# A change to a kernel

A Trainium2 kernel in Tile for eight cores. Each change is traced through the code before it is run; then its result is given, and at the end why.

## The inputs

From the reference program:

~~~python
D_MODEL = 1024
BATCH = 1
SEQ = 2048
DEPTH = 1
CHUNK = 64
N_HEADS_TOTAL = 16
HEAD_DIM = D_MODEL // N_HEADS_TOTAL
N_HEADS_A = 4
LEFT_CHUNKS = 8
BAND = (LEFT_CHUNKS + 1) * CHUNK
MAX_REL = 128
N_HEADS_B = 4
Q_BLOCK = 128
N_HEADS_C = 8
DECAY_LORA = D_MODEL // 16
AAA_LORA = D_MODEL // 16
GATE_LORA = D_MODEL // 8
WIDTH_A = N_HEADS_A * HEAD_DIM
WIDTH_B = N_HEADS_B * HEAD_DIM
WIDTH_C = N_HEADS_C * HEAD_DIM
MIX_WIDTH = WIDTH_A + WIDTH_B + WIDTH_C
COLS_A = 3 * WIDTH_A
COLS_B = 3 * WIDTH_B + N_HEADS_B
COLS_C = 3 * WIDTH_C + DECAY_LORA + AAA_LORA + GATE_LORA
IN_COLS = COLS_A + COLS_B + COLS_C
C_SPLITS = [int(s) for s in np.cumsum([WIDTH_C, WIDTH_C, WIDTH_C, DECAY_LORA, AAA_LORA])]
D_FF = ((8 * D_MODEL // 3 + 127) // 128) * 128
CONV_W = 3
RMS_EPS = 1e-6
LNX_EPS = 64e-5
NEG_INF = -1e30
kernel_name = "hybrid_chunked_fox_rwkv7_convglu"
_drawn_inputs = setup_float32
def setup_float32(seed: int = 0) -> dict:
    key = jax.random.key(0)
    ks = iter(jax.random.split(key, 32))
    nrm = lambda shape, s: jax.random.normal(next(ks), shape, jnp.float32) * s
    L = DEPTH
    return {
        "x": jax.random.normal(next(ks), (BATCH, SEQ, D_MODEL), jnp.float32),
        "mix_norm_g": 1.0 + nrm((L, D_MODEL), 0.02),
        "w_in": nrm((L, D_MODEL, IN_COLS), D_MODEL ** -0.5),
        "q_norm_a": 1.0 + nrm((L, HEAD_DIM), 0.02),
        "k_norm_a": 1.0 + nrm((L, HEAD_DIM), 0.02),
        "rel_bias": nrm((L, N_HEADS_A, 2 * MAX_REL + 1), 0.5),
        "q_norm_b": 1.0 + nrm((L, HEAD_DIM), 0.02),
        "k_norm_b": 1.0 + nrm((L, HEAD_DIM), 0.02),
        "forget_bias": 3.0 + nrm((L, N_HEADS_B), 0.5),
        "shift_mu": jax.random.uniform(next(ks), (L, COLS_C), jnp.float32),
        "w0": -2.0 + nrm((L, WIDTH_C), 0.5),
        "w2": nrm((L, DECAY_LORA, WIDTH_C), 0.5 * DECAY_LORA ** -0.5),
        "a0": nrm((L, WIDTH_C), 0.1),
        "a2": nrm((L, AAA_LORA, WIDTH_C), AAA_LORA ** -0.5),
        "g2": nrm((L, GATE_LORA, WIDTH_C), GATE_LORA ** -0.5),
        "k_k": 0.85 + nrm((L, N_HEADS_C, HEAD_DIM), 0.05),
        "k_a": 1.0 + nrm((L, N_HEADS_C, HEAD_DIM), 0.05),
        "r_k": nrm((L, N_HEADS_C, HEAD_DIM), 0.1),
        "lnx_g": 1.0 + nrm((L, WIDTH_C), 0.02),
        "lnx_b": nrm((L, WIDTH_C), 0.02),
        "w_out": nrm((L, MIX_WIDTH, D_MODEL), MIX_WIDTH ** -0.5),
        "ffn_norm_g": 1.0 + nrm((L, D_MODEL), 0.02),
        "w_up": nrm((L, D_MODEL, 2 * D_FF), D_MODEL ** -0.5),
        "conv_w": nrm((L, CONV_W, D_FF), CONV_W ** -0.5),
        "conv_b": nrm((L, D_FF), 0.02),
        "w_down": nrm((L, D_FF, D_MODEL), D_FF ** -0.5),
    }
def setup_float32(seed=0):
    import zlib
    import numpy as np
    out = dict(_drawn_inputs(seed))
    spreads = {}
    factors = {'mix_norm_g': 3.333,
     'q_norm_a': 8.0,
     'k_norm_a': 8.0,
     'rel_bias': 3.243,
     'q_norm_b': 8.0,
     'k_norm_b': 8.0,
     'w2': 2.832,
     'a0': 3.545,
     'k_k': 7.831,
     'lnx_g': 8.0,
     'lnx_b': 7.6,
     'ffn_norm_g': 3.843,
     'conv_b': 5.876}
    for name, (base, spread) in spreads.items():
        noise = np.random.default_rng([zlib.crc32(name.encode()), seed]).standard_normal(out[name].shape)
        drawn = base * np.exp(spread * noise) if base else spread * noise
        out[name] = __import__('jax').numpy.asarray(drawn.astype(out[name].dtype))
    for name, factor in factors.items():
        out[name] = (out[name] * factor).astype(out[name].dtype)
    return out
def setup_inputs():
    return {k: jnp.asarray(v).astype(jnp.bfloat16) for k, v in setup_float32(0).items()}
~~~

## The kernel

This version passes the check below. Parts that the changes do not touch are left out, as marked.

~~~python
from concourse import mybir
import concourse.bass as bass
from concourse.masks import make_identity
AF = mybir.ActivationFunctionType
OP = mybir.AluOpType
AX = mybir.AxisListType
bf = mybir.dt.bfloat16
f32 = mybir.dt.float32
NEG = -1e30
GROUPS = [list(range(8))]
EIGHT = ("core_a", "core_b", "hbm")
FOUR = ("core_a", "core_b")
def input_shard_spec():
    return {
        "rel_bias": (None, FOUR, None),
        "forget_bias": (None, FOUR),
        "w0": (None, EIGHT),
        "w2": (None, None, EIGHT),
        "a0": (None, EIGHT),
        "a2": (None, None, EIGHT),
        "g2": (None, None, EIGHT),
        "k_k": (None, EIGHT, None),
# ... lines 23 to 27 left out
def kernel(tc, ins, outs):
    nc = tc.nc
    T = 2048
    DC = 1024
# ... lines 32 to 34 left out
    def mm(out, l, r, start=True, stop=True):
        nc.tensor.matmul(out, l, r, start=start, stop=stop)
    x_d = ins["x"][0]
    w_in = ins["w_in"][0]
    mu_d = ins["shift_mu"][0]
    import contextlib
    est = contextlib.ExitStack()
    cst = est.enter_context(tc.sbuf_pool(name="cst", bufs=1))
    big = est.enter_context(tc.sbuf_pool(name="big", bufs=1))
    ps = est.enter_context(tc.psum_pool(name="ps", bufs=1))
    dr = est.enter_context(tc.tile_pool(name="dr", bufs=1, space=bass.MemoryType.DRAM))
    ACT = mybir.EngineType.Activation
    NOSYNC = mybir.DependencyInfo(mybir.DependencyClass.NoSync, mybir.DependencyReason.DATA)
    turn = [0]
    TAGB = {"r": 3, "s": 3, "o": 2}
    def pst(tag=None, dt=f32):
        if tag is None:
            tag = "rsorsors"[turn[0] % 8]
            turn[0] += 1
        return ps.tile([128, 512 if dt == f32 else 1024], dt, tag=tag, name="pst" + tag, bufs=TAGB[tag])
    def at(off, shape, dt, name, bufs=1):
        return big.tile(shape, dt, name=name, tag=name, offset=off, bufs=bufs)
    NF = 22
    FF = 2816
    R1, RO, R2, RD, RX = 0, 45056, 61440, 106496, 151552
    xT = at(0, [128, 8, T + 16], bf, "xT")
    Wrk = at(33024, [128, 8, 128], bf, "Wrk")
# ... lines 62 to 68 left out
    lsh = at(57728, [128, 2, 256], bf, "lsh")
    epsm = at(R2 + 24576, [128, T], bf, "epsm")
    rr = at(R2 + 16384, [128, 1025], bf, "rr")
    wv = w_in.rearrange("(k p) c -> p k c", p=128)
    vrows = cst.tile([11, 128], bf, name="vrows")
    vrows2 = cst.tile([96, 128], bf, name="vrows2")
    grow = cst.tile([8, 128], bf, name="grow")
    lo, hi = slice(0, 64), slice(64, 128)
    def wload(eng, W, dst, width, src):
        eng.dma_start(out=W[:, :, dst:dst + width], in_=wv[:, :, src])
    def xload(h):
        for kt in range(8):
            nc.sync.dma_start(out=xT[:, kt, 16 + 1024 * h:16 + 1024 * h + 1024],
                              in_=x_d[1024 * h:1024 * h + 1024, 128 * kt:128 * kt + 128], transpose=True)
    CB = 1540
    v2 = lambda src: src.unsqueeze(0)
    SP = mybir.EngineType.SP
    with tc.manual_schedule(engines={SP}):
# ... lines 87 to 92 left out
        wload(nc.sync, Wq, 64, 64, bass.ds(hd * 64 + 768, 64))
        nc.sync.dma_start(out=vrows2[0:8, :], in_=ins["ffn_norm_g"][0].rearrange("(k p) -> k p", p=128))
        nc.sync.dma_start(out=vrows2[8:74, :], in_=ins["conv_w"][0].rearrange("i (k p) -> (i k) p", p=128))
        nc.sync.dma_start(out=vrows2[74:96, :], in_=ins["conv_b"][0].rearrange("(k p) -> k p", p=128))
    gd = nc.gpsimd.dma_start
    DVE = mybir.EngineType.DVE
    PE = mybir.EngineType.PE
    POOL = mybir.EngineType.Pool
    region = contextlib.ExitStack()
    region.enter_context(tc.manual_schedule(engines={ACT, DVE, PE}))
    pool_region = contextlib.ExitStack()
    pool_region.enter_context(tc.manual_schedule(engines={POOL}))
    nc.scalar.dma_start(out=grow[:], in_=ins["mix_norm_g"][0].rearrange("(k p) -> k p", p=128))
    for i, dst in ((0, 0), (1, 64)):
        wload(nc.scalar, Wrk, dst, 64, bass.ds(pid * 64 + (CB + 512 * i), 64))
# ... lines 108 to 112 left out
    ident = cst.tile([128, 128], bf, name="ident")
    make_identity(nc, ident[:])
    for row, s_ in enumerate((mu_d[bass.ds(pid * 64, 64)], mu_d[bass.ds(pid * 64 + 512, 64)], ins["w0"][0], ins["a0"][0],
                              ins["k_k"][0, 0], ins["k_a"][0, 0], ins["r_k"][0, 0])):
        gd(out=vrows[row:row + 1, 0:64], in_=v2(s_))
    gd(out=vrows[7:9, :], in_=mu_d[1536:1792].rearrange("(k p) -> k p", p=128))
    for row, n_ in ((9, "k"), (10, "q")):
        gd(out=vrows[row:row + 1, 0:64], in_=v2(ins[n_ + "_norm_a"][0]))
        gd(out=vrows[row:row + 1, 64:128], in_=v2(ins[n_ + "_norm_b"][0]))
    w2s = cst.tile([128, 64], bf, name="w2s")
    gd(out=w2s[0:64, :], in_=ins["w2"][0])
    gd(out=w2s[64:128, :], in_=ins["a2"][0])
    omr = cst.tile([128, 64], bf, name="omr")
    fb = cst.tile([128, 1], bf, name="fb")
    fbf = cst.tile([128, 1], f32, name="fbf")
    rows = cst.tile([128, 3, 64], bf, name="rows")
    g2s = cst.tile([128, 64], bf, name="g2s")
    tabr = at(RD + 12416, [1, 768], bf, "tabr")
    ext = dr.tile([1, 768], bf, name="ext")
    lev = {}
    def level_masks(ns):
      for n in ns:
          m = cst.tile([128, 128], bf, name=f"lev{n}")
          h = n // 2
          nc.gpsimd.memset(m[:], 0.0)
          v = m[:].rearrange("p (a b) -> p a b", b=n)
          nc.gpsimd.memset(v[:, :, 0:h], 1.0)
          nc.gpsimd.affine_select(out=v, in_=v, compare_op=OP.is_ge, fill=0.0, base=-h, pattern=[[-n, 128 // n], [0, n]], channel_multiplier=1)
          nc.gpsimd.affine_select(out=v, in_=v, compare_op=OP.is_ge, fill=0.0, base=n - 1, pattern=[[n, 128 // n], [0, n]], channel_multiplier=-1)
          nc.gpsimd.tensor_tensor(m[:], m[:], ident[:], op=OP.add)
          lev[n] = m
    nc.vector.memset(xT[:, :, 0:16], 0.0)
    ones = cst.tile([128, 128], bf, name="ones")
    nc.vector.memset(ones[:], 1.0)
    onef = cst.tile([128, 128], f32, name="onef")
    nc.vector.memset(onef[:], 1.0)
    epsb = cst.tile([128, 4], f32, name="epsb")
    nc.vector.memset(epsb[:, 0:1], 64e-5)
    nc.vector.memset(epsb[:, 1:2], 1e-6)
    blk = cst.tile([128, 128], bf, name="blk")
# ... lines 153 to 155 left out
    vf = cst.tile([128, 115], f32, name="vf")
    vo = cst.tile([128, 16], f32, name="vo")
    rkv = cst.tile([128, 2], bf, name="rkv")
    nc.vector.memset(rkv[:], 0.0)
    def fold(W, act=False):
        for kt in range(8):
            if act:
                nc.scalar.activation(W[:, kt, :], W[:, kt, :], AF.Copy, scale=vf[:, kt:kt + 1])
            else:
                nc.vector.tensor_scalar(W[:, kt, :], W[:, kt, :], vf[:, kt:kt + 1], None, op0=OP.mult)
    rTs = [cst.tile([128, 4], f32, name=f"rT{i}") for i in range(4)]
    for t_ in (rr, kr):
        nc.vector.memset(t_[:, 0:1], 0.0)
    nc.vector.memset(rinv[:, 0:1], 1.0)
# ... lines 170 to 176 left out
    XO, PO, DO = RX + 22592, RX + 26688, RX + 29760
    vt = at(RX + 30592, [128, 16, 64], bf, "vt")
    rs = at(RX + 32640, [128, 1024], bf, "rs")
    ks = at(RX + 34688, [128, 1024], bf, "ks")
    rk = at(RX + 36736, [128, 1024], bf, "rk")
    was = at(RD + 14336, [128, T], bf, "was")
    fz = cst.tile([128, 16], f32, name="fz")
    xres = cst.tile([128, 8, 258], bf, name="xres")
    def proj(out, W, c0, rhs_of):
        for kt in range(8):
            mm(out, W[:, kt, c0:c0 + 128], rhs_of(kt), start=(kt == 0), stop=(kt == 7))
    def shift(dst, src, mcol, n0, n1):
        nc.vector.tensor_scalar(dst[:, n0:n1], src[:, 1 + n0:1 + n1], vo[:, mcol - 8:mcol - 7], None, op0=OP.mult)
        nc.vector.scalar_tensor_tensor(dst[:, n0:n1], src[:, n0:n1], vf[:, mcol:mcol + 1], dst[:, n0:n1], op0=OP.mult, op1=OP.add)
    def evac_rk(tb, prk, what=None):
        c0 = 512 * tb
        rb = rinv[:, 1 + c0:513 + c0]
        hf, o = tb // 2, (tb % 2) * 512
        if what in (None, 0):
            nc.vector.tensor_tensor(kr[64 * hf:64 * hf + 64, 1 + o:513 + o], prk[64:128, :], rb[64:128, :], op=OP.mult)
        if what in (None, 1):
            nc.vector.tensor_tensor(rr[64 * hf:64 * hf + 64, 1 + o:513 + o], prk[0:64, :], rb[0:64, :], op=OP.mult)
        if tb == 1:
            nc.vector.tensor_copy(kr[64:128, 0:1], kr[0:64, 1024:1025])
            nc.vector.tensor_copy(rr[64:128, 0:1], rr[0:64, 1024:1025])
    def rinv_of(tb, pp):
        c0 = 512 * tb
        nc.scalar.activation(rinv[:, 1 + c0:513 + c0], pp[:], AF.Ln, scale=1.0 / 1024, bias=epsb[:, 1:2])
        nc.scalar.activation(rinv[:, 1 + c0:513 + c0], rinv[:, 1 + c0:513 + c0], AF.Exp, scale=-0.5)
    def epsm_of(tb, pp):
        nc.vector.tensor_scalar(epsm[:, 512 * tb:512 * tb + 512], pp[:], 1e-6 / 1024, 1e-12, op0=OP.mult, op1=OP.add)
    def rT_of(tb):
        c0 = 512 * tb
        for j in range(4):
            nc.sync.dma_start(out=rTs[tb][:, j:j + 1], in_=rinv[0:1, 1 + c0 + 128 * j:129 + c0 + 128 * j].unsqueeze(2))
    def values(tt):
        pv = pst("s")
        for kt in range(8):
            mm(pv[:, 0:193], xT[:, kt, 16 + 128 * tt:144 + 128 * tt], Wv[:, kt, :], start=(kt == 0), stop=(kt == 7))
        sc = rTs[tt // 4][:, tt % 4:tt % 4 + 1]
        nc.scalar.activation(vt[:, tt, :], pv[:, 0:64], AF.Copy, scale=sc)
        nc.scalar.activation(vAB[:, tt, :, 0:64], pv[:, 64:192].rearrange("p (a b) -> p a b", b=64), AF.Copy, scale=sc)
        nc.scalar.activation(fz[:, tt:tt + 1], pv[:, 192:193], AF.Copy, scale=sc)
    def square(xq, h, kt):
        xs = xT[:, kt, 16 + 1024 * h:1040 + 1024 * h]
        if kt in (0, 2, 4, 6, 7):
            nc.vector.tensor_tensor(xq[:, kt, :], xs, xs, op=OP.mult)
        else:
            nc.scalar.activation(xq[:, kt, :], xs, AF.Square)
    def ss_mm(pp, xq, kt, i):
        mm(pp[:], ones[:], xq[:, kt, 512 * i:512 * i + 512], start=(kt == 0), stop=(kt == 7))
    def rk_mm(pp, kt, tb):
        mm(pp[:], Wrk[:, kt, :], xT[:, kt, 16 + 512 * tb:528 + 512 * tb], start=(kt == 0), stop=(kt == 7))
    def lora_mm():
        pw = [pst("r"), pst("s")]
        for i in range(2):
            proj(pw[i][:, 0:257], Wl, 128 * i, lambda kt: xT[:, kt, bass.ds(pid * 256 + 15, 257)])
        return pw
    def lora(pw):
        ro = rinv[:, bass.ds(pid * 256, 257)]
        for i in range(2):
            nc.vector.tensor_tensor(lown[:, i, :], pw[i][:, 0:257], ro, op=OP.mult)
            nc.vector.tensor_scalar(lsh[:, i, :], lown[:, i, 1:257], vo[:, 7 + i:8 + i], None, op0=OP.mult)
            nc.vector.scalar_tensor_tensor(lsh[:, i, :], lown[:, i, 0:256], vf[:, 15 + i:16 + i], lsh[:, i, :], op0=OP.mult, op1=OP.add)
            if i == 0:
                nc.scalar.activation(lsh[0:64, 0, :], lsh[0:64, 0, :], AF.Tanh)
            else:
                nc.scalar.activation(lsh[:, 1, :], lsh[:, 1, :], AF.Sigmoid)
    def share():
        dst = [t_[:].rearrange("p (r c) -> p r c", r=8) for t_ in (was, gls)]
        with tc.collective(replica_groups=GROUPS, shared_outs=dst, sems=2) as cc:
            n_ = [cc.remote_dma_broadcast_einops(dst[i], lsh[:, i, :], remote_sem=cc.sems[i], repeat="R p c -> S p R c") for i in range(2)]
            for i in range(2):
                cc.wait_inc(cc.sems[i], n_[i], acquire=[dst[i]])
    ld = at(RD + 18432, [128, 8, 129], f32, "ld")
    av = at(RD + 22560, [128, 8, 128], bf, "av")
    def gates(q):
        pz = pst("r" if q == 0 else "s")
        pa_ = pst("s")
        for hf in range(2):
            cc0 = 1024 * hf + 512 * q
            mm(pz[64 * hf:64 * hf + 64, :], w2s[0:64, :], was[0:64, cc0:cc0 + 512])
            mm(pa_[64 * hf:64 * hf + 64, :], w2s[64:128, :], was[64:128, cc0:cc0 + 512])
        nc.scalar.activation(ld[:, 4 * q:4 * q + 4, 1:129], pz[:].rearrange("p (a b) -> p a b", b=128), AF.Sigmoid, bias=vf[:, 10:11])
        nc.scalar.activation(av[:, 4 * q:4 * q + 4, :], pa_[:].rearrange("p (a b) -> p a b", b=128), AF.Sigmoid, bias=vf[:, 11:12])
    def norm_sq(pp):
        sq = at(R2 + 36864, [128, 512], bf, "sq", bufs=4)
        nc.scalar.activation(sq[:], pp[:], AF.Square)
        return sq
    def norm_mm(sq, eps_ap, tag):
        p2 = pst(tag)
        mm(p2[:], blk[:], sq[:], start=True, stop=False)
        if len(eps_ap.shape) == 4:
            eps_ap = eps_ap.rearrange("p i o t -> p i (o t)")
            mm(p2[:].rearrange("p (i t) -> p i t", t=128), blk[:], eps_ap, start=False, stop=True)
        else:
            mm(p2[:], blk[:], eps_ap, start=False, stop=True)
        return p2
    def norm_fa(p2):
        fa = at(R2 + 32768, [128, 512], f32, "fa", bufs=2)
        nc.scalar.activation(fa[:], p2[:], AF.Ln, scale=1.0 / 64)
        nc.scalar.activation(fa[:], fa[:], AF.Exp, scale=-0.5)
        return fa
    def norm_out(pp, fa, gcol, dstA, dstB):
        nc.vector.scalar_tensor_tensor(dstA, pp[0:64, :], vf[0:64, gcol:gcol + 1], fa[0:64, :], op0=OP.mult, op1=OP.mult)
        nc.vector.scalar_tensor_tensor(dstB, pp[64:128, :], vf[64:128, gcol:gcol + 1], fa[64:128, :], op0=OP.mult, op1=OP.mult)
    def k_mm(tb, tag="r"):
        pk = pst(tag)
        proj(pk[:], Wk, 0, lambda kt: xT[:, kt, 16 + 512 * tb:528 + 512 * tb])
        return pk
    def k_eps(tb):
        return epsm[:, 512 * tb:512 * tb + 512]
    def q_eps(j):
        return epsm[:].rearrange("p (i two t) -> p i two t", two=2, t=128)[:, 4 * j:4 * j + 4, bass.ds(par, 1), :]
    def k_out(tb, pk, fa):
        norm_out(pk, fa, 17, kA[0:64, 512 * tb:512 * tb + 512], kB[0:64, 512 * tb:512 * tb + 512])
    def q_mm(j, tag):
        pq = pst(tag)
        own = xT[:, :, 16:16 + T].rearrange("p k (i two t) -> p k i two t", two=2, t=128)
        for kt in range(8):
            mm(pq[:].rearrange("p (i t) -> p i t", t=128), Wq[:, kt, :],
               own[:, kt, 4 * j:4 * j + 4, bass.ds(par, 1), :].rearrange("p i o t -> p i (o t)"), start=(kt == 0), stop=(kt == 7))
        return pq
    def q_out(j, pq, fa):
        norm_out(pq, fa, 18, qA[0:64, 512 * j:512 * j + 512], qB[0:64, 512 * j:512 * j + 512])
    m0 = at(RD + 24640, [128, 4, 129], f32, "m0")
    cl = at(RD + 26720, [128, 8, 129], f32, "cl")
    E5 = float(-0.6065306597126334)
    cm = cst.tile([128, 8], f32, name="cm")
    P = at(RD + 30848, [128, 8, 129], bf, "P")
# ... lines 307 to 310 left out
    AR = at(RD, [128, 8, 2, 128], bf, "AR")
    Bt = at(RD + 4096, [128, 8, 128], bf, "Bt")
    Kt = at(RD + 6144, [128, 8, 128], bf, "Kt")
    V = at(RD + 8192, [128, 16, 64], bf, "V")
    Sp = at(RD + 10240, [64, 17, 64], bf, "Sp")
    Vc = at(RX + 38784, [128, 16, 64], bf, "Vc")
    vm = cst.tile([128, 16], f32, name="vm")
    bon = cst.tile([128, 16], f32, name="bon")
    vs1 = at(R2 + 28672, [128, 16, 64], bf, "vs1")
    vs2 = at(R2 + 30720, [128, 16, 64], bf, "vs2")
    def vmix(q):
        sl = slice(8 * q, 8 * q + 8)
        nc.gpsimd.tensor_tensor(vs1[:, sl, :], vt[:, sl, :], omr[:].unsqueeze(1).to_broadcast([128, 8, 64]), op=OP.mult)
        nc.gpsimd.tensor_tensor(vs2[:, sl, :], vt[:, sl, :], rows[:, 0:1, :].to_broadcast([128, 8, 64]), op=OP.mult)
    def vshift(q):
        vq = V[:, 8 * q:8 * q + 8, :]
        sl = slice(8 * q, 8 * q + 8)
        pv = pst("s")
        sl = slice(8 * q, 8 * q + 8)
        fl = lambda t_: t_.rearrange("p a b -> p (a b)")
        mm(pv[:], ident[:], fl(vs1[:, sl, :]), start=True, stop=False)
        mm(pv[:], shm[:], fl(vs2[:, sl, :]), start=False, stop=False)
        f0 = 64 if q == 0 else 0
        mm(pv[:, f0:], shb[:], fl(vs2[:, 8 * q - (q > 0):8 * q + 7, :]), start=False, stop=True)
        nc.scalar.activation(vq, pv[:].rearrange("p (a b) -> p a b", b=64), AF.Copy)
    def vmean(q):
        vq = V[:, 8 * q:8 * q + 8, :]
        m_ = vm[:, 8 * q:8 * q + 8]
        nc.vector.reduce_sum(m_, vq, axis=AX.X)
        nc.vector.tensor_scalar(m_, m_, 1.0 / 64, None, op0=OP.mult)
        nc.gpsimd.tensor_tensor(Vc[:, 8 * q:8 * q + 8, :], vq, m_.unsqueeze(2).to_broadcast([128, 8, 64]), op=OP.subtract)
    v4 = lambda t_, q: t_[:, 512 * q:512 * q + 512].rearrange("p (a b) -> p a b", b=128)
    def prep_decay(q):
        cs = slice(4 * q, 4 * q + 4)
        nc.vector.tensor_tensor_scan(cl[:, cs].rearrange("p a b -> p (a b)"), m0[:].rearrange("p a b -> p (a b)"),
                                     ld[:, cs].rearrange("p a b -> p (a b)"), 0.0, op0=OP.mult, op1=OP.add)
        nc.vector.tensor_copy(cm[:, cs], cl[:, cs, 64])
        nc.vector.tensor_tensor(cl[:, cs], cl[:, cs], cm[:, cs].unsqueeze(2).to_broadcast([128, 4, 129]), op=OP.subtract)
    def decay_exp(q):
        cs = slice(4 * q, 4 * q + 4)
        nc.scalar.activation(P[:, cs], cl[:, cs], AF.Exp, scale=E5)
        nc.scalar.activation(Pi[:, cs], cl[:, cs, 1:129], AF.Exp, scale=-E5)
    def prep_k2(q):
        f = slice(512 * q, 512 * q + 512)
        avf = av[:, 4 * q:4 * q + 4].rearrange("p a b -> p (a b)")
        nc.gpsimd.tensor_scalar(k2[:, f], avf, vf[:, 13:14], vo[:, 5:6], op0=OP.mult, op1=OP.add)
        nc.gpsimd.tensor_tensor(k2[:, f], k2[:, f], ks[:, f], op=OP.mult)
    def prep(q):
        cs = slice(4 * q, 4 * q + 4)
        f = slice(512 * q, 512 * q + 512)
        rn = rns[q]
        avf = av[:, cs].rearrange("p a b -> p (a b)")
        nc.vector.scalar_tensor_tensor(kq[:, f], kq[:, f], float(2.0 ** 10), rn[:], op0=OP.mult, op1=OP.mult)
        nc.vector.tensor_tensor(ksq[:, f], kq[:, f], avf, op=OP.mult)
        nc.vector.tensor_tensor(Bt[:, cs], v4(ksq, q), Pi[:, cs], op=OP.mult)
        nc.vector.tensor_tensor(AR[:, cs, 0, :], v4(kq, q), P[:, cs, 0:128], op=OP.mult)
        nc.vector.tensor_tensor(AR[:, cs, 1, :], v4(rs, q), P[:, cs, 1:129], op=OP.mult)
        nc.vector.tensor_tensor(Kt[:, cs], v4(k2, q), Pi[:, cs], op=OP.mult)
    def prep_late(q):
        cs = slice(4 * q, 4 * q + 4)
        f = slice(512 * q, 512 * q + 512)
        db = Dl[:, cs].unsqueeze(2).to_broadcast([128, 4, 128])
        nc.gpsimd.tensor_tensor(Bt2[:, cs], Bt[:, cs], db, op=OP.mult)
        nc.gpsimd.tensor_tensor(Kt2[:, cs], Kt[:, cs], db, op=OP.mult)
        nc.gpsimd.tensor_tensor(rk[:, f], rs[:, f], k2[:, f], op=OP.mult)
    nc.vector.memset(kA[64:128, :], -1.0)
    nc.vector.memset(kB[64:128, :], -1.0)
# ... lines 378 to 380 left out
    fold(Wrk)
    xq = at(R2, [128, 8, 1024], bf, "xq")
    for kt in range(5):
        square(xq, 0, kt)
# ... lines 385 to 413 left out
    gd(out=rows[:, 0, :], in_=mu_d[bass.ds(pid * 64 + 1024, 64)].partition_broadcast(128))
    gd(out=fb[:], in_=ins["forget_bias"][0].partition_broadcast(128))
    gd(out=rows[:, 1, :], in_=ins["lnx_g"][0].partition_broadcast(128))
    gd(out=rows[:, 2, :], in_=ins["lnx_b"][0].partition_broadcast(128))
    gd(out=g2s[:], in_=ins["g2"][0])
    gd(out=tabr[:, 511:768], in_=ins["rel_bias"][0])
    shm = cst.tile([128, 128], bf, name="shm")
    nc.gpsimd.memset(shm[:], 0.0)
    nc.gpsimd.affine_select(out=shm[:], in_=shm[:], compare_op=OP.not_equal, fill=1.0, base=-1, pattern=[[1, 128]], channel_multiplier=-1)
    shb = cst.tile([128, 128], bf, name="shb")
    nc.gpsimd.memset(shb[:], 0.0)
    nc.gpsimd.affine_select(out=shb[:, 0:1], in_=shb[:, 0:1], compare_op=OP.not_equal, fill=1.0, base=-127, pattern=[[0, 1]], channel_multiplier=1)
    lmask = cst.tile([128, 4, 128], bf, name="lmask")
# ... lines 427 to 431 left out
    m2T = cst.tile([128, 128], bf, name="m2T")
# ... lines 433 to 436 left out
    triu = cst.tile([128, 128], f32, name="triu")
    nc.gpsimd.affine_select(out=triu[:], in_=onef[:], compare_op=OP.is_ge, fill=0.0, base=0, pattern=[[1, 128]], channel_multiplier=-1)
    identf = cst.tile([128, 128], f32, name="identf")
    make_identity(nc, identf[:])
    level_masks((4, 8, 16))
    flip = cst.tile([128, 128], bf, name="flip")
    nc.gpsimd.memset(flip[:], 0.0)
    nc.gpsimd.affine_select(out=flip[:], in_=flip[:], compare_op=OP.not_equal, fill=1.0, base=-127, pattern=[[1, 128]], channel_multiplier=1)
    cwide = cst.tile([128, 384], bf, name="cwide")
    nc.gpsimd.memset(cwide[:], 0.0)
    nc.gpsimd.affine_select(out=cwide[:], in_=cwide[:], compare_op=OP.is_ge, fill=NEG, base=128, pattern=[[-1, 384]], channel_multiplier=1)
    maskB = cst.tile([128, 256], bf, name="maskB")
# ... lines 449 to 453 left out
    bandr = cst.tile([128, 640], bf, name="bandr")
    e0 = ext[:]
    nc.gpsimd.dma_start(out=bandr[:], in_=bass.AP(e0.tensor, e0.offset, [[1, 128], [1, 640]]))
    band = cst.tile([128, 640], bf, name="band")
    biasA = cst.tile([128, 768], bf, name="biasA")
    def bias_a():
        nc.gpsimd.memset(biasA[:], NEG)
        for c0, c1 in ((0, 512), (512, 640)):
            pf = pst("s")
            mm(pf[:, 0:c1 - c0], flip[:], bandr[:, c0:c1])
            nc.scalar.activation(band[:, c0:c1], pf[:, 0:c1 - c0], AF.Copy)
        nc.gpsimd.memset(band[0:64, 576:640], NEG)
        nc.gpsimd.memset(band[64:128, 0:64], NEG)
        nc.gpsimd.tensor_copy(biasA[:, bass.ds(par * 128, 640)], band[:])
    pk = [None] * 4
    prk0, xq = prk, at(R2, [128, 8, 1024], bf, "xq")
    rinv_of(0, ss[0])
    epsm_of(0, ss[0])
    pk[0] = k_mm(0, "o")
    rinv_of(1, ss[1])
    square(xq, 1, 0)
    evac_rk(0, prk0[0])
    pk[1] = k_mm(1, "o")
    square(xq, 1, 1)
    square(xq, 1, 2)
    epsm_of(1, ss[1])
    sq0 = norm_sq(pk[0])
    square(xq, 1, 3)
    square(xq, 1, 4)
    evac_rk(1, prk0[1])
    square(xq, 1, 5)
    sq1 = norm_sq(pk[1])
    square(xq, 1, 6)
    square(xq, 1, 7)
    fold(Wl)
    ss = [pst("r"), pst("r")]
    for kt in range(8):
        for i in range(2):
            ss_mm(ss[i], xq, kt, i)
        if kt == 2:
            p2 = norm_mm(sq0, k_eps(0), "r")
            fa0 = norm_fa(p2)
        if kt == 5:
            p2 = norm_mm(sq1, k_eps(1), "r")
            fa1 = norm_fa(p2)
    rT_of(0)
    rT_of(1)
    rinv_of(2, ss[0])
    rinv_of(3, ss[1])
    k_out(0, pk[0], fa0)
    k_out(1, pk[1], fa1)
    nc.scalar.preload_act_table_set("sigmoid_and_others")
    pw = lora_mm()
    lora(pw)
    share()
    rT_of(2)
    rT_of(3)
    prk = [pst("s"), pst("s")]
    for i in range(2):
        for kt in range(8):
            rk_mm(prk[i], kt, 2 + i)
    evac_rk(2, prk[0], 0)
    epsm_of(2, ss[0])
    epsm_of(3, ss[1])
    evac_rk(2, prk[0], 1)
    values(0)
    def keys(q):
        f = slice(512 * q, 512 * q + 512)
        shift(ks, kr, 9, 512 * q, 512 * q + 512)
        nc.vector.tensor_scalar(kq[:, f], ks[:, f], vf[:, 12:13], None, op0=OP.mult)
        nc.vector.tensor_tensor(ksq[:, f], kq[:, f], kq[:, f], op=OP.mult)
    rns = []
    def norm_k(q):
        pn = pst("r")
        mm(pn[:], blk[:], ksq[:, 512 * q:512 * q + 512])
        rn = at(R2 + 20480, [128, 512], f32, "rn", bufs=2)
        nc.vector.tensor_scalar(rn[:], pn[:], 1e-24, float(2.0 ** 20), op0=OP.max, op1=OP.mult)
        rns.append(rn)
    gates(0)
    evac_rk(3, prk[1])
    gates(1)
    back = nc.scalar.preload_act_table_set("natural_log_exp_and_others")
    keys(0)
    prep_k2(0)
    pk[2] = k_mm(2, "o")
    prep_decay(0)
    norm_k(0)
    fold(Wq)
    pk[3] = k_mm(3, "o")
    Dl = cst.tile([128, 8], f32, name="Dl")
    D = cst.tile([64, 16], f32, name="D")
    Bt2 = at(RD + 22656, [128, 8, 128], bf, "Bt2")
    Kt2 = at(RD + 24704, [128, 8, 128], bf, "Kt2")
    def scales():
        nc.vector.tensor_tensor(Dl[:, 0:7], cl[:, 0:7, 128], cm[:, 1:8], op=OP.add)
        nc.vector.memset(Dl[:, 7:8], 0.0)
        cmx = cst.tile([64, 1], f32, name="cmx")
        nc.vector.tensor_copy(cmx[:], cm[64:128, 0:1])
        nc.vector.tensor_tensor(Dl[0:64, 7:8], cl[0:64, 7, 128:129], cmx[:], op=OP.add)
    def scales_exp():
        nc.scalar.activation(Dl[:], Dl[:], AF.Exp, scale=E5)
    def scales_copy():
        nc.vector.tensor_copy(D[:, 0:8], Dl[0:64, :])
        nc.vector.tensor_copy(D[:, 8:16], Dl[64:128, :])
    Atok = at(RD + 12416, [128, 16, 2, 64], bf, "Atok")
    Bneg = at(RD + 16512, [128, 16, 64], bf, "Bneg")
    Ktok = at(RD + 18560, [128, 16, 64], bf, "Ktok")
    Hh = at(RD + 20608, [64, 16, 64], bf, "Hh")
    Rh = at(RD + 22656, [64, 16, 128], bf, "Rh")
    LM = at(R2, [128, 16, 4, 128], bf, "LM")
    TT = at(R2 + 16384, [128, 16, 128], bf, "TT")
    TN = at(R2 + 20480, [128, 16, 128], bf, "TN")
    AU = at(R2 + 24576, [128, 16, 2, 64], bf, "AU")
    Gt = at(R2 + 41088, [64, 16, 64], bf, "Gt")
    Na = at(R2 + 43136, [64, 8, 64], bf, "Na")
    dD = at(RX + 30592, [64, 16, 64], bf, "dD")
    Gc = at(RX + 32640, [64, 8, 64], bf, "Gc")
# ... lines 571 to 574 left out
    def tok(q, k_):
        src, dst, sgn = ((lambda c_: AR[:, c_, 0, :], Atok[:, :, 0, :], 1.0), (lambda c_: Bt2[:, c_, :], Bneg[:], -1.0),
                         (lambda c_: Kt2[:, c_, :], Ktok[:], 1.0))[k_]
        pb = pst("r", bf)
        for i in range(4):
            nc.tensor.transpose(pb[:, 128 * i:128 * i + 128], src(4 * q + i), ident[:])
        pv4 = pb[:, 0:512].rearrange("p (c h k) -> p h c k", h=2, k=64)
        for hf in range(2):
            nc.scalar.activation(dst[:, 8 * hf + 4 * q:8 * hf + 4 * q + 4], pv4[:, hf], AF.Copy, scale=sgn)
    def lm_mm(grp):
        cs = [4 * grp + i for i in range(4)]
        sl = slice(4 * grp, 4 * grp + 4)
        for j in cs:
            hs = slice(64 * (j // 8), 64 * (j // 8) + 64)
            c_ = j % 8
            pl = pst("r")
            ar = AR[hs, c_, :, :].rearrange("p a b -> p (a b)")
            mm(pl[:, 0:256], Bt[hs, c_, :], ar)
            mm(pl[:, 256:512], Kt[hs, c_, :], ar)
            lmj = LM[:, j].rearrange("p a b -> p (a b)")
            if j % 2 == 0:
                nc.vector.tensor_tensor(lmj, pl[:], lmask[:].rearrange("p a b -> p (a b)"), op=OP.mult)
            else:
                nc.scalar.activation(lmj[:, 0:256], pl[:, 0:256], AF.Copy, scale=-1.0)
                nc.scalar.activation(lmj[:, 256:512], pl[:, 256:512], AF.Copy)
                l4 = lmj.rearrange("p (a b t) -> p a b t", b=2, t=128)
                nc.gpsimd.affine_select(out=l4, in_=l4, compare_op=OP.is_ge, fill=0.0, base=-1, pattern=[[0, 2], [1, 2], [1, 128]], channel_multiplier=-1)
    def lm_fin(grp):
        cs = [4 * grp + i for i in range(4)]
        sl = slice(4 * grp, 4 * grp + 4)
        sel = nc.gpsimd.affine_select(out=LM[:, sl, 0, :], in_=LM[:, sl, 0, :], compare_op=OP.not_equal, fill=1.0, base=0, pattern=[[0, 4], [1, 128]],
                                channel_multiplier=-1)
        nc.vector.tensor_tensor(TT[:, sl], LM[:, sl, 0, :], b4(m2T), op=OP.mult)
        pb = pst("r", bf)
        for i, j in enumerate(cs):
            nc.tensor.transpose(pb[:, 128 * i:128 * i + 128], TT[:, j, :], ident[:])
        nc.scalar.activation(TN[:, sl].rearrange("p a b -> p (a b)"), pb[:, 0:512], AF.Copy)
        return sel
    def level_x(n, grp):
        px = pst("r")
        for i in range(4):
            j = 4 * grp + i
            mm(px[:, 128 * i:128 * i + 128], LM[:, j, 0, :], TN[:, j, :])
        X = at(XO, [128, 4, 128], bf, "X", bufs=4)
        nc.vector.tensor_tensor(X[:], p4(px), b4(lev[n]), op=OP.mult)
        return X
# ... lines 621 to 635 left out
    def mv(grp):
        cs = [4 * grp + i for i in range(4)]
        sl = slice(4 * grp, 4 * grp + 4)
        pm = pst("r")
        for i, j in enumerate(cs):
            mm(pm[:, 64 * i:64 * i + 64], LM[:, j, 2, :], Vc[:, j, :])
        nc.scalar.activation(Atok[:, sl, 1, :], pm[:, 0:256].rearrange("p (a b) -> p a b", b=64), AF.Copy)
    def fin1(grp):
        cs = [4 * grp + i for i in range(4)]
        sl = slice(4 * grp, 4 * grp + 4)
        pa_ = pst("r")
        for i, j in enumerate(cs):
            mm(pa_[:, 128 * i:128 * i + 128], TT[:, j, :], Atok[:, j].rearrange("p a b -> p (a b)"))
        nc.scalar.activation(AU[:, sl].rearrange("p a b c -> p a (b c)"), p4(pa_), AF.Copy)
# ... lines 650 to 667 left out
    def pair(grp):
        pc = pst("r")
        for p in range(2):
            j = 4 * grp + 2 * p
            mm(pc[0:64, 64 * p:64 * p + 64], Na[:, 2 * grp + p, :], Gt[:, j + 1, :])
        for p in range(2):
            j = 4 * grp + 2 * p
            mm(pc[0:64, 128 + 64 * p:192 + 64 * p], Gt[:, j + 1, :], Hh[:, j, :])
        nc.scalar.activation(Gc[:, 2 * grp:2 * grp + 2].rearrange("p a b -> p (a b)"), pc[0:64, 0:128], AF.Copy)
        nc.vector.tensor_tensor(Hc[:, 2 * grp:2 * grp + 2], pc[0:64, 128:256].rearrange("p (a b) -> p a b", b=64),
                                Hh[:, 4 * grp:4 * grp + 4].rearrange("p (a two) b -> p a two b", two=2)[:, :, 1, :], op=OP.add)
    def fin3(grp):
        cs = [4 * grp + i for i in range(4)]
        sl = slice(4 * grp, 4 * grp + 4)
        hs = slice(64 * (grp // 2), 64 * (grp // 2) + 64)
        pr = pst("r")
        for i, j in enumerate(cs):
            mm(pr[hs, 128 * i:128 * i + 128], AU[:, j, 0, :], LM[:, j, 1, :])
        nc.vector.tensor_tensor(Rh[:, sl], pr[hs, :].rearrange("p (a b) -> p a b", b=128), AR[hs, 4 * (grp % 2):4 * (grp % 2) + 4, 1, :], op=OP.add)
    t1 = cst.tile([128, 16], f32, name="t1")
    t2 = cst.tile([128, 16], f32, name="t2")
    tot = cst.tile([128, 17], f32, name="tot")
    cr = cst.tile([16, 128], f32, name="cr")
    def forget_a():
        nc.vector.tensor_scalar(fz[:], fz[:], fbf[:, 0:1], None, op0=OP.add)
        nc.vector.tensor_scalar(t1[:], fz[:], -1.0, None, op0=OP.mult)
        nc.vector.tensor_tensor(t1[:], t1[:], fz[:], op=OP.max)
        nc.vector.tensor_scalar(t2[:], fz[:], -1.0, 0.0, op0=OP.mult, op1=OP.max)
        nc.vector.memset(tot[:, 0:1], 0.0)
    def forget_ln():
        nc.scalar.activation(t1[:], t1[:], AF.Exp, scale=-1.0)
        nc.scalar.activation(t1[:], t1[:], AF.Ln, bias=onef[:, 0:1])
    def forget_add():
        nc.vector.tensor_tensor(t1[:], t1[:], t2[:], op=OP.add)
    def forget_b():
        pc = pst("s")
        mm(pc[:, 0:16], triu[:], t1[:])
        mm(pc[:, 16:32], onef[:], t1[:])
        nc.vector.tensor_tensor_scan(tot[:, 1:17], onef[:, 0:16], pc[:, 16:32], 0.0, op0=OP.mult, op1=OP.add)
        nc.vector.tensor_tensor(t2[:], pc[:, 0:16], tot[:, 0:16], op=OP.add)
    def forget_c():
        pc = pst("s")
        nc.tensor.transpose(pc[0:16, 0:128], t2[:], identf[:])
        nc.vector.tensor_copy(cr[:], pc[0:16, 0:128])
    def forget_d():
        for i in range(3):
            ch = cst.tile([16, 128], bf, name=f"ch{i}")
            nc.vector.tensor_copy(ch[:], cr[:])
            if i < 2:
                nc.vector.tensor_tensor(cr[:], cr[:], ch[:], op=OP.subtract)
            last_row = nc.gpsimd.dma_start(out=kB[65 + i:66 + i, :].rearrange("o (a b) -> o a b", b=128), in_=ch[:])
        return last_row
    GG = at(RD + 26752, [128, 16, 64], bf, "GG")
    BB = at(RD + 28800, [128, 16, 64], bf, "BB")
# ... lines 722 to 725 left out
    s2 = cst.tile([128, 16], f32, name="s2")
    sendC = at(R2 + 28672, [128, 8, 258], bf, "sendC")
    sendAB = at(R2 + 32800, [128, 8, 130], bf, "sendAB")
    recvC = at(R2 + 34880, [128, 8, 258], bf, "recvC")
    recvAB = at(R2 + 39008, [128, 8, 130], bf, "recvAB")
    r16 = lambda i_: rows[:, i_:i_ + 1, :].to_broadcast([128, 16, 64])
    def gate_mm(q):
        pg = pst("r")
        for i in range(8):
            j = 8 * q + i
            mm(pg[:, 64 * i:64 * i + 64], gls[:, 128 * j:128 * j + 128], g2s[:])
        nc.scalar.activation(gt[:, 8 * q:8 * q + 8, :].rearrange("p a b -> p (a b)"), pg[:], AF.Copy)
    def bonus():
        pbn = pst("r")
        for c_ in range(8):
            mm(pbn[:, 2 * c_:2 * c_ + 2], rk[:, 128 * c_:128 * c_ + 128], rkv[:])
        nc.vector.tensor_copy(bon[:].rearrange("p (h c) -> p c h", h=2), pbn[:, 0:16].rearrange("p (c h) -> p c h", h=2))
        nc.gpsimd.tensor_tensor(GG[:], gt[:], r16(1), op=OP.mult)
        nc.gpsimd.tensor_tensor(BB[:], V[:], bon[:].unsqueeze(2).to_broadcast([128, 16, 64]), op=OP.mult)
        nc.gpsimd.tensor_tensor(BB[:], BB[:], r16(2), op=OP.add)
        nc.gpsimd.tensor_tensor(BB[:], BB[:], gt[:], op=OP.mult)
    def out_norm(q):
        qs = slice(8 * q, 8 * q + 8)
        y_ = pys[q][:].rearrange("p (a b) -> p a b", b=64)
        nc.scalar.activation(ysq[:, qs, :], y_, AF.Square)
        nc.vector.reduce_sum(s2[:, qs], ysq[:, qs, :], axis=AX.X)
        nc.scalar.activation(s2[:, qs], s2[:, qs], AF.Ln, scale=1.0 / 64, bias=epsb[:, 0:1])
        nc.scalar.activation(s2[:, qs], s2[:, qs], AF.Exp, scale=-0.5)
    def out_gate(q):
        qs = slice(8 * q, 8 * q + 8)
        y_ = pys[q][:].rearrange("p (a b) -> p a b", b=64)
        b_ = yb[:, qs, :]
        nc.vector.tensor_tensor(b_, y_, s2[:, qs].unsqueeze(2).to_broadcast([128, 8, 64]), op=OP.mult)
        nc.vector.tensor_tensor(b_, b_, GG[:, qs, :], op=OP.mult)
        nc.vector.tensor_tensor(ypad[:, qs, bass.ds(par * 64, 64)], b_, BB[:, qs, :], op=OP.add)
    def out_send(q):
        pb = pst("r", bf)
        for i in range(8):
            nc.tensor.transpose(pb[:, 128 * i:128 * i + 128], ypad[:, 8 * q + i, :], ident[:])
        nc.scalar.activation(sendC[:, 4 * q:4 * q + 4, 2:258], pb[:].rearrange("p (a b) -> p a b", b=256), AF.Copy)
    odd = lambda t_, q: t_[:, 8 * q:8 * q + 8, :].rearrange("p (a two) b -> p a two b", two=2)
    pys = [None, None]
    def inner(q):
        pys[q] = pst("r")
        for i in range(8):
            j = 8 * q + i
            o = pys[q][:, 64 * i:64 * i + 64]
            mm(o, LM[:, j, 1, :], AU[:, j, 1, :], start=(i == 0), stop=False)
            mm(o, LM[:, j, 3, :], Vc[:, j, :], start=False, stop=False)
    def state(m):
        pS = pst("r")
        mm(pS[0:64, 0:64], Gc[:, m, :], Sp[:, 2 * m, :])
        nc.vector.tensor_tensor(Sp[:, 2 * m + 2, :], pS[0:64, 0:64], Hc[:, m, :], op=OP.add)
    def outer(q):
        pO = pst("r")
        for i in range(4):
            mm(pO[0:64, 64 * i:64 * i + 64], Gt[:, 8 * q + 2 * i, :], Sp[:, 8 * q + 2 * i, :])
        nc.vector.tensor_tensor(odd(Sp, q)[:, :, 1, :], pO[0:64, 0:256].rearrange("p (a b) -> p a b", b=64), odd(Hh, q)[:, :, 0, :], op=OP.add)
    def finish(q):
        for i in range(8):
            j = 8 * q + i
            mm(pys[q][:, 64 * i:64 * i + 64], Rh[:, j, :], Sp[:, j, :], start=False, stop=(i == 7))
    def recurrence():
        order = (0, 2, 1, 3)
        steps = [(4, 0), (4, 2)]
        for a_, b_ in zip(seq[1:], seq[:-1]):
            steps += [(a_, 0), (b_, 1), (a_, 2), (b_, 3)]
        steps += [(128, 1), (128, 3)]
        done = []
        Xn = level_x(*steps[0])
        for k_, (n, g_) in enumerate(steps):
            Xk = Xn
            if k_ + 1 < len(steps):
                Xn = level_x(*steps[k_ + 1])
            level_u(n, g_, Xk, k_ % 2 == 1)
            yield
# ... lines 802 to 848 left out
        yield
        outer(1)
        yield
        finish(1)
        yield
        out_norm(1)
        out_send(0)
        yield
        yield
        out_gate(1)
        yield
        yield
        out_send(1)
        nc.vector.tensor_copy(sendC[:, 1:8, 0:2], sendC[:, 0:7, 256:258])
        with tc.collective(replica_groups=GROUPS, shared_outs=[recvC[:]], sems=1) as cc:
            (rv,) = cc.sems
            n_ = cc.remote_dma_broadcast_einops(recvC[:], sendC[:], remote_sem=rv, rearrange="R p S c -> S p R c")
            cc.wait_inc(rv, n_, acquire=[recvC[:]])
        yield
    seq = (4, 8, 16, 32, 64, 128)
    def rn_exp(q):
        nc.scalar.activation(rns[q][:], rns[q][:], AF.Ln)
        nc.scalar.activation(rns[q][:], rns[q][:], AF.Exp, scale=-0.5)
    rn_exp(0)
    sq2 = norm_sq(pk[2])
    decay_exp(0)
    shift(rs, rr, 8, 0, 512)
    pq0 = q_mm(0, "s")
    prep(0)
    pq1 = q_mm(1, "s")
    sq3 = norm_sq(pk[3])
    sq0 = norm_sq(pq0)
    keys(1)
    prep_k2(1)
    bias_a()
    pool_region.close()
    p2 = norm_mm(sq2, k_eps(2), "r")
    values(1)
    lm_mm(0)
    norm_k(1)
    fk2 = norm_fa(p2)
    prep_decay(1)
    p2 = norm_mm(sq0, q_eps(0), "r")
    lm_mm(2)
    rn_exp(1)
    decay_exp(1)
    shift(rs, rr, 8, 512, 1024)
    k_out(2, pk[2], fk2)
    lm_fin(0)
    sq1 = norm_sq(pq1)
    fa0 = norm_fa(p2)
    p3 = norm_mm(sq3, k_eps(3), "r")
    prep(1)
    lm_fin(2)
    q_out(0, pq0, fa0)
    steps = recurrence()
    il = contextlib.ExitStack()
    def pass1(i, q_t, k_t, blocks, m_ap, m_from):
        nb = len(blocks)
        nbank = (nb + 3) // 4
        mx = at(DO, [128, 4], f32, "mx", bufs=4)
        mb = at(DO + 128, [128, 1], bf, "mb", bufs=4)
        for b_ in range(nbank):
            bl = blocks[4 * b_:4 * b_ + 4]
            w_ = 128 * len(bl)
            pS = pst("s")
            ms = [x_ for x_ in range(len(bl)) if 4 * b_ + x_ >= m_from]
            mm(pS[:, 0:w_], q_t[:, 128 * i:128 * i + 128], k_t[:, 128 * bl[0]:128 * bl[0] + w_], start=True, stop=not ms)
            if ms:
                mo = (4 * b_ + ms[0] - m_from) * 128
                mm(pS[:, 128 * ms[0]:w_], ident[:], m_ap[:, mo:mo + w_ - 128 * ms[0]], start=False, stop=True)
            nc.vector.reduce_max(mb[:] if nbank == 1 else mx[:, b_:b_ + 1], pS[:, 0:w_], axis=AX.X)
            if b_ == nbank - 1 and nbank > 1:
                nc.vector.reduce_max(mb[:], mx[:, 0:nbank], axis=AX.X)
            yield mb
    def max_row(i, q_t, mb):
        po = pst("o")
        mm(po[0:1, 128:256], mb[:], ident[:])
        nc.vector.tensor_copy(q_t[64:65, 128 * i:128 * i + 128], po[0:1, 128:256])
        return po
    def pass2(po, i, q_t, k_t, v_t, blocks, m_ap, m_from, ycol):
        nb = len(blocks)
        nbank = (nb + 3) // 4
        held = None
        def weigh(b_, bl, pT):
            for x_, kb in enumerate(bl):
                mm(po[:, 0:65], pT[:, 128 * x_:128 * x_ + 128], vAB[:, kb, v_t, :], start=(b_ == 0 and x_ == 0),
                   stop=(b_ == nbank - 1 and x_ == len(bl) - 1))
        for b_ in range(nbank):
            bl = blocks[4 * b_:4 * b_ + 4]
            w_ = 128 * len(bl)
            pS = pst("s")
            for x_, kb in enumerate(bl):
                o = pS[:, 128 * x_:128 * x_ + 128]
                g_ = 4 * b_ + x_
                mm(o, k_t[:, 128 * kb:128 * kb + 128], q_t[:, 128 * i:128 * i + 128], start=True, stop=g_ < m_from)
                if g_ >= m_from:
                    mm(o, m_ap[:, 128 * (g_ - m_from):128 * (g_ - m_from) + 128], ident[:], start=False, stop=True)
            pT = at(PO, [128, 512], bf, "pT", bufs=3)
            nc.scalar.activation(pT[:, 0:w_], pS[:, 0:w_], AF.Exp)
            if held:
# ... lines 950 to 952 left out
        weigh(*held)
        rc = at(DO + 320, [128, 1], f32, "rc", bufs=2)
        nc.vector.reciprocal(rc[:], po[:, 64:65])
        nc.vector.tensor_scalar(yAB[:, i, ycol:ycol + 64], po[:, 0:64], rc[:, 0:1], None, op0=OP.mult)
# ... lines 957 to 966 left out
    def attend():
        mbs, pos = {}, {}
        for t_ in range(18):
            a_ = pass1(*jobs[t_][0]) if t_ < 16 else iter(())
            c_ = pass2(pos[t_ - 2], *jobs[t_ - 2][1]) if t_ >= 2 else iter(())
            first = True
            go_a = go_c = True
            while go_a or go_c:
                r_ = next(a_, None)
                go_a = r_ is not None
                if go_a:
                    mbs[t_] = r_
                if first and 1 <= t_ < 17:
                    j_ = jobs[t_ - 1][0]
                    pos[t_ - 1] = max_row(j_[0], j_[1], mbs[t_ - 1])
                first = False
                go_c = next(c_, 0) is None
                yield
    wu = []
    wo = at(RO, [128, 8, 1024], bf, "wo")
    wud = ins["w_up"][0].rearrange("(k p) (g c) -> p k g c", p=128, g=2)
    def late_loads(rows_in):
        wod = ins["w_out"][0]
        wl = []
        wl.append(nc.sync.dma_start(out=wo[0:64, 0:4, :], in_=wod[0:256, :].rearrange("(h p) c -> p h c", p=64)))
        wl.append(nc.sync.dma_start(out=wo[64:128, 0:4, :], in_=wod[256:512, :].rearrange("(h p) c -> p h c", p=64)))
        wl.append(nc.sync.dma_start(out=wo[:, 4:8, :], in_=wod[512:1024, :].rearrange("(h p) c -> p h c", p=128)))
        wu.append(at(R1, [128, 8, 2, 1408], bf, "wu0"))
        for s_ in range(2):
            for g_ in range(2):
                wl.append(nc.sync.dma_start(out=wu[0][:, :, g_, 704 * s_:704 * s_ + 704], in_=wud[:, :, g_, 704 * s_:704 * s_ + 704]))
        tc.add_manual_dep(wl[0].ins, rows_in.ins.name, mybir.DependencyInfo(mybir.DependencyClass.Sync, mybir.DependencyReason.DATA), reason="small loads first")
        for a_, b_ in zip(wl[1:], wl[:-1]):
            tc.add_manual_dep(a_.ins, b_.ins.name, NOSYNC, reason="load order")
        nc.gpsimd.memset(ypad[:], 0.0)
        nc.gpsimd.memset(sendC[:, 0, 0:2], 0.0)
        nc.gpsimd.memset(sendAB[:, 0, 0:2], 0.0)
    hold = {}
    def side(i_):
        if i_ < 14:
            values(2 + i_)
        if i_ == 0:
            hold["fk3"] = norm_fa(p3)
        elif i_ == 1:
            lm_mm(1)
            hold["p2"] = norm_mm(sq1, q_eps(1), "r")
        elif i_ == 2:
            lm_mm(3)
            k_out(3, pk[3], hold["fk3"])
        elif i_ == 3:
            hold["fa"] = norm_fa(hold["p2"])
            lm_fin(1)
        elif i_ == 5:
            q_out(1, pq1, hold["fa"])
        elif i_ == 6:
            last = lm_fin(3)
            il.enter_context(tc.issue_after(last.ins))
        elif i_ == 7:
            vmix(0)
        elif i_ == 8:
            scales()
        elif i_ == 10:
            scales_exp()
        elif i_ == 12:
            scales_copy()
            prep_late(0)
            prep_late(1)
            level_masks((32, 64, 128))
            nc.gpsimd.tensor_tensor(dD[:], ident[0:64, 0:64].unsqueeze(1).to_broadcast([64, 16, 64]),
                                    D[:].unsqueeze(2).to_broadcast([64, 16, 64]), op=OP.mult)
        elif i_ == 15:
            forget_a()
        elif i_ == 16:
            vmix(1)
        elif i_ == 17:
            forget_ln()
        elif i_ == 19:
            forget_add()
        elif i_ == 20:
            forget_b()
        elif i_ == 22:
            forget_c()
            vshift(0)
        elif i_ == 24:
            hold["rows"] = forget_d()
            vshift(1)
        elif i_ == 26:
            vmean(0)
        elif i_ == 27:
            vmean(1)
        elif i_ == 29:
            pgv = pst("s", bf)
            nc.tensor.transpose(pgv[:, 0:96], vrows2[:], ident[0:96, 0:96])
            nc.vector.tensor_copy(vf[:, 19:115], pgv[:, 0:96])
            nc.gpsimd.tensor_copy(xres[:], xT[:, :, bass.ds(pid * 256 + 14, 258)])
            late_loads(hold["rows"])
    g1, g2 = steps, attend()
    for k_ in range(80):
        next(g1, None)
        side(k_)
        if k_ >= 2:
            next(g2, None)
        if k_ >= 56 and k_ % 2:
            next(g2, None)
    for g_ in (g1, g2):
        for _ in g_:
# ... lines 1073 to 1078 left out
    region.close()
    il.close()
    act = at(RX, [128, NF, 256], bf, "act")
    x1 = at(RX + 11264, [128, 8, 258], f32, "x1")
# ... lines 1083 to 1097 left out
    nc.vector.tensor_copy(mAB[:, :, 130:258], rAB[:, :, 1, 2:130])
    wu.append(at(R2, [128, 8, 2, 1408], bf, "wu1"))
    prev = None
    dmas = []
# ... lines 1102 to 1105 left out
    wd = at(RD, [128, NF, 1024], bf, "wd")
    wdd = ins["w_down"][0].rearrange("(k p) c -> p k c", p=128)
    for s_ in range(2):
        dmas.append(nc.sync.dma_start(out=wd[:, 11 * s_:11 * s_ + 11, :], in_=wdd[:, 11 * s_:11 * s_ + 11, :]))
    for a_, b_ in zip(dmas[1:], dmas[:-1]):
        tc.add_manual_dep(a_.ins, b_.ins.name, NOSYNC, reason="load order")
# ... lines 1112 to 1129 left out
    for f_ in range(NF):
# ... lines 1131 to 1136 left out
        for k_ in range(8):
            mm(pv[:, 0:256], w_[:, k_, 1, fo:fo + 128], h2[:, k_, 2:258], start=(k_ == 0), stop=(k_ == 7))
        gn = at(RX + 11264, [128, 258], f32, "gn", bufs=2)
        nc.vector.tensor_tensor(gn[:], pg[:, 0:258], r2[:], op=OP.mult)
        c1 = at(RX + 37120, [128, 256], f32, "c1", bufs=2)
        nc.scalar.activation(c1[:], gn[:, 0:256], AF.Identity, scale=cw(0, f_), bias=cw(3, f_))
        nc.vector.scalar_tensor_tensor(c1[:], gn[:, 1:257], cw(1, f_), c1[:], op0=OP.mult, op1=OP.add)
        nc.vector.scalar_tensor_tensor(c1[:], gn[:, 2:258], cw(2, f_), c1[:], op0=OP.mult, op1=OP.add)
        s_ = at(RX + 39168, [128, 256], bf, "s_", bufs=2)
        nc.scalar.activation(s_[:], c1[:], AF.Silu)
        vn = at(RX + 13376, [128, 256], f32, "vn", bufs=2)
        nc.vector.tensor_tensor(vn[:], pv[:, 0:256], r2[:, 2:258], op=OP.mult)
        nc.vector.tensor_tensor(act[:, f_, :], vn[:], s_[:], op=OP.mult)
# ... lines 1150 to 1153 left out
    for i_, (tt, n0, w_) in enumerate(pieces):
        every.append(at(R1 + 16 * (1024 * tt + n0), [128, 8, w_], bf, f"every{i_}"))
    with tc.collective(replica_groups=GROUPS, shared_outs=[e_[:] for e_ in every], sems=len(pieces)) as cc:
        for i_, (tt, n0, w_) in enumerate(pieces):
# ... lines 1158 to 1169 left out
~~~

## The check

Each version is built for the chip and then run in the instruction-level simulator with its race detector on. The run must end, and the outputs must be finite and agree with the reference within bounds. A version can fail by a data race, a semaphore race, a deadlock, NaN or inf, wrong values, a read of memory that it has not written, or a refusal by the build. The simulator fills memory that was never written with NaN and refuses most reads of bytes that still belong to an earlier tile. Tile gives a tile its slot at its first write; tiles of one tag take their slots in the order in which the code first writes them, while other ready work may be reordered; a deadlock over slots is found when the kernel is built.

## Change 1, to the kernel above

~~~diff
--- before.py
+++ after.py
@@ -526,7 +526,7 @@
     def norm_k(q):
         pn = pst("r")
         mm(pn[:], blk[:], ksq[:, 512 * q:512 * q + 512])
-        rn = at(R2 + 20480, [128, 512], f32, "rn", bufs=2)
+        rn = at(R2 + 28672, [128, 512], f32, "rn", bufs=2)
         nc.vector.tensor_scalar(rn[:], pn[:], 1e-24, float(2.0 ** 20), op0=OP.max, op1=OP.mult)
         rns.append(rn)
     gates(0)
@@ -885,23 +885,29 @@
     p2 = norm_mm(sq2, k_eps(2), "r")
     values(1)
     lm_mm(0)
+    shift(rs, rr, 8, 512, 1024)
     norm_k(1)
     fk2 = norm_fa(p2)
     prep_decay(1)
     p2 = norm_mm(sq0, q_eps(0), "r")
     lm_mm(2)
+    lm_fin(0)
     rn_exp(1)
     decay_exp(1)
-    shift(rs, rr, 8, 512, 1024)
-    k_out(2, pk[2], fk2)
-    lm_fin(0)
+    values(2)
+    lm_fin(2)
     sq1 = norm_sq(pq1)
+    values(3)
+    steps = recurrence()
+    next(steps)
     fa0 = norm_fa(p2)
     p3 = norm_mm(sq3, k_eps(3), "r")
     prep(1)
-    lm_fin(2)
+    k_out(2, pk[2], fk2)
+    values(4)
+    next(steps)
+    values(5)
     q_out(0, pq0, fa0)
-    steps = recurrence()
     il = contextlib.ExitStack()
     def pass1(i, q_t, k_t, blocks, m_ap, m_from):
         nb = len(blocks)
@@ -1003,24 +1009,23 @@
         nc.gpsimd.memset(sendAB[:, 0, 0:2], 0.0)
     hold = {}
     def side(i_):
-        if i_ < 14:
-            values(2 + i_)
+        if i_ < 10:
+            values(6 + i_)
         if i_ == 0:
             hold["fk3"] = norm_fa(p3)
-        elif i_ == 1:
             lm_mm(1)
             hold["p2"] = norm_mm(sq1, q_eps(1), "r")
+        elif i_ == 1:
+            lm_mm(3)
+            lm_fin(1)
         elif i_ == 2:
-            lm_mm(3)
+            hold["fa"] = norm_fa(hold["p2"])
             k_out(3, pk[3], hold["fk3"])
-        elif i_ == 3:
-            hold["fa"] = norm_fa(hold["p2"])
-            lm_fin(1)
+        elif i_ == 4:
+            last = lm_fin(3)
+            il.enter_context(tc.issue_after(last.ins))
         elif i_ == 5:
             q_out(1, pq1, hold["fa"])
-        elif i_ == 6:
-            last = lm_fin(3)
-            il.enter_context(tc.issue_after(last.ins))
         elif i_ == 7:
             vmix(0)
         elif i_ == 8:
~~~

### Trace

1. The diff, hunk by hunk.
 - `norm_k`: `rn` moves from R2+20480 to R2+28672. Shape [128, 512] f32 and bufs=2 stay: 2 × 2048 B.
 - Prologue: `shift(rs, rr, 8, 512, 1024)` goes ahead of `norm_k(1)`. `lm_fin(0)` and `lm_fin(2)` go ahead of `prep(1)`, and `k_out(2)` goes after it. `values(2)` to `values(5)` are inserted, and two `next(steps)` run early. Tags r, s and o, and tiles TT, TN, X, fa and sq, are touched.
 - `side`: `values(6 + i_)` for i_ < 10; `lm_mm(1)` and `norm_mm(sq1)` at 0, `lm_mm(3)` and `lm_fin(1)` at 1, the second q factor at 2, `lm_fin(3)` with `issue_after` at 4.

2. The `rn` move. The old bytes R2+20480..24576 are exactly TN (16·128·2 = 4096 B). `lm_fin(0)` now writes TN before `prep(1)` reads `rns[1]`, so the old place would make TN wait on a later read in DVE order. The new bytes are R2+28672..32768. Below, `epsm` ends at 24576+4096 = 28672; above, `fa` starts at 32768. `xq` ends at R2+16384. The first write of `vs1` is `vmix(0)` at side 7, traced after `prep(1)`, the last reader of `rn`. Offsets of `kr`, `rinv` and others are left out; no printed line puts one in this range.

3. TT against `rr`. `rr` fills R2+16384..18434 and TT starts at R2+16384. The last read of `rr` is `shift(rs, rr, 8, 512, 1024)`. It now stands before `lm_fin(0)`, whose `nc.vector.tensor_tensor(TT[:, sl], ...)` is the first TT write. Both are on DVE in the manual order, and Tile orders the overlay. `rs[512:1024]` is still written before `prep(1)`. Closed.

4. Do the early `lm_fin` calls have their data? `lm_mm(0)` uses j=0..3, c_=0..3 on partitions 0..63; `lm_mm(2)` uses j=8..11, again c_=0..3, on partitions 64..127. These come from `prep(0)`. `prep(1)` supplies c_=4..7, needed by `lm_mm(1)` and `lm_mm(3)`, which still follow it. Each `lm_fin` follows its own `lm_mm`.

5. The first recurrence trip: `level_x(4,0)`, `level_x(4,2)`, `level_u(4,0)`. `seq` is set before `rn_exp(0)`, so the names exist.

6. Question: does a later trip reach group 1 too soon? The steps are (4,0), (4,2), (8,0), (4,1), (8,2), (4,3), and so on; `level_x(4,1)` is issued when the step at index 2 runs. With one yield per step that would be the third `next`, at k_=0, before `lm_fin(1)`.

7. That count disagrees with the passing code: one yield per step would issue `level_x(32,0)` at the tenth `next`, k_=9, while `lev[32]` is only stored at side 12, a KeyError. So the left-out lines after the printed `yield` must hold more yields. Two per step fit: `level_x(4,1)` then comes at the fifth `next`, formerly k_=4 after `lm_fin(1)` at side 3, now k_=2 after side 1. `level_x(4,3)` comes at the ninth: formerly k_=8 after side 6, now k_=6 after side 4. `level_x(32,0)` comes at the nineteenth, now k_=16, after side 12. On that reading the two-place shift of `lm_fin` matches the two early trips.

8. What else does the recurrence take from `side`? `tok` needs `Bt2` and `Kt2` (side 12), `mv` needs `Vc` (sides 26 and 27), and fin2 is partly left out. The recurrence is two trips earlier against these unmoved sides. The call sites are left out, so this margin stays open. No printed line shows a breach.

9. X at XO: four 1024 B slots, RX+22592..26688, PO starting right after. X is now written before `prep(1)`. Could an operand of `prep(1)` lie there? `rs` is at RX+32640, P at RD+30848. The places of `Pi`, `kq`, `ksq` and `k2` are left out, so this overlay cannot be settled; the printed offsets show no collision.

10. Tag r, three banks. `norm_mm(sq0, ...)` is held from its write until `fa0`, across `lm_mm(2)`, two `lm_fin`, and the first recurrence trip. Every printed user takes one transient bank, leaving two to turn over. The old code also held it across five allocations, `lm_mm(2)` and `lm_fin(0)`, so a freed slot need not be the oldest. `p3` is held until side 0, then `hold["p2"]` until side 2: one held bank at a time. level_u is partly left out.

11. Tag s, three banks. `pq0` and `pq1` hold two, and `values(2)` to `values(5)` use the third one after another, each freed by its ACT copies. `q_out(0)` frees one before the loop; `q_out(1)` stays at side 5. Tag o: `pk[2]` is freed by `k_out(2)` before the loop, so the first `max_row` has a bank; `pk[3]` is freed at side 2. No slot waits on a later instruction.

12. fa, two slots: `fk2` and `fa0` are both live until `k_out(2)` and `q_out(0)`, which precede `fk3`. At side 2, `hold["fa"]` takes the second slot while `fk3` is live, then `k_out(3)` reads `fk3`. Two at once, never three. sq, four slots: `sq1` follows the last reads of the first pair and of `sq2`. Closed.

13. Values. Sides 0..9 give `values(6)` to `values(15)`, so with the earlier ones all sixteen run once. `vmix(0)` at 7 needs 0..7: `values(7)` runs at side 1. `vmix(1)` at 16 and `forget_a` at 15 follow side 9. `rTs[0]` and `rTs[1]` are filled long before `values(2)` to `values(5)`.

14. epsm against AU: both start at R2+24576. The last epsm read, `norm_mm(sq1, q_eps(1), "r")`, is now at side 0. `fin1` writes AU; its call site is left out, but it needs Atok and finished TT, so it comes late in the recurrence. The early `issue_after` queues only later-traced Pool work behind `lm_fin(3)`, so it adds no cycle.

15. PSUM engine conflicts: all moved work takes whole-bank tiles through `pst`. The Trainium skill's PSUM page calls for guarding by bank and quadrant; separate live banks and Tile's waits do so here. Operands, dtypes and engines are unchanged.

16. Weighing: the riskiest new access is the early TN write with `rn` live, closed by `rn = at(R2 + 28672, ...)`. The next, `rr` under TT, is closed by the hoisted shift. What remains is the unprinted timing in the recurrence and the unprinted operand places; a fault there would show as an unwritten read or a slot deadlock. Forecast: it passes.

Verdict before the run: it passes the check (chance of passing: 72 in 100).

### Result

The version passed the check.

## Why change 1 passed

A near version deadlocked:

~~~text
concourse.bass_interp.DeadlockException: Deadlock detected!
Tile TT_656 (needed by I-803, InstTensorTensor from kernel.py::607) is waiting for a slot of tag 'TT' (without tag= or offset=, a tile's tag is its name) of pool 'big' (bufs=1); live tiles on the bytes of that tag's free slots: rr_123.
If tiles on the same bytes must be live at the same time, give one of them other bytes, for example with offset= or a larger ring window.
Core 0, ins I-805, InstMatmult from kernel.py::610 deadlocked waiting for instruction I-803, InstTensorTensor from kernel.py::607 to complete in instruction I-805
[cut]
~~~

From that version to this one:

~~~diff
--- before.py
+++ after.py
@@ -527,5 +527,5 @@
         pn = pst("r")
         mm(pn[:], blk[:], ksq[:, 512 * q:512 * q + 512])
-        rn = at(R2 + 20480, [128, 512], f32, "rn", bufs=2)
+        rn = at(R2 + 28672, [128, 512], f32, "rn", bufs=2)
         nc.vector.tensor_scalar(rn[:], pn[:], 1e-24, float(2.0 ** 20), op0=OP.max, op1=OP.mult)
         rns.append(rn)
@@ -886,4 +886,5 @@
     values(1)
     lm_mm(0)
+    shift(rs, rr, 8, 512, 1024)
     norm_k(1)
     fk2 = norm_fa(p2)
@@ -895,5 +896,4 @@
     decay_exp(1)
     values(2)
-    shift(rs, rr, 8, 512, 1024)
     lm_fin(2)
     sq1 = norm_sq(pq1)
~~~

The change pulls `lm_fin(0)` ahead of `rn_exp(1)` and of the shift's former place, and `lm_fin(2)` ahead of `prep(1)`, so TT and TN get their first writes earlier. The place most likely to break is the overlay at R2+16384: `rr` fills 2050 bytes from there, and TT starts on the same byte. The rule comes from the message: TT, with bufs=1, waits while `rr` is live on its bytes.

ACT, DVE and PE are in `manual_schedule`, so code order decides. Here `shift(rs, rr, 8, 512, 1024)`, the last printed read of `rr`, stands before `norm_k(1)`, ahead of `lm_fin(0)`. `rr` can be released before `nc.vector.tensor_tensor(TT[:, sl], LM[:, sl, 0, :], b4(m2T), op=OP.mult)`.

The near version had that shift after `values(2)`, behind `lm_fin(0)`. Its message names TT_656 waiting on `rr_123`, needed by a tensor_tensor; a matmul waits behind it. The shift that would free `rr` sat later on the same DVE order: a cycle.

The other differing line moves `rn` from R2+20480, the 4096 bytes of TN, to R2+28672. `lm_fin(0)` writes TN on ACT, and `rn_exp(1)`, which works on `rns[1]` on ACT, now stands after it, so the old place would probably block TN likewise. That second block was not run; the message names only TT.

On a chip. No chip run of this version is shown, and a pass in the simulator leaves that open.

The trace in hindsight. The forecast was right. Step 3 decided it: the hoisted shift ends `rr` before TT's first write. Step 2 closed the TN overlay with the right bytes; 20480+4096 = 24576 and 28672+4096 = 32768 hold. Its reason is false, and so is the matching line of step 1: `lm_fin(0)` already stood ahead of `prep(1)` in the passing code, with `rn` at the old place. TN's first write is on ACT, so it could wait there for `prep(1)` on DVE. What is new is that `lm_fin(0)` stands ahead of `rn_exp(1)`, which uses `rns[1]` on ACT as well. Step 7 inferred two yields per step from left-out lines of `recurrence`, and steps 8, 9, 10 and 14 left call sites, operand places or `level_u` open. The pass settles those doubts for the checker only, without confirming the assumed yield count.

To carry over. When a change moves a tile's first write earlier on a manually ordered engine, list every older tile on the same bytes and check that its last use on that engine stands before that write in code order, and that a later use on another engine does not wait for the write or for work behind it; otherwise move that use or the bytes.
